# A change to a kernel

A Trainium2 kernel in raw Bass for eight cores. Each change is traced through the code before it is run; then its result is given, and at the end why.

## The inputs

From the reference program:

~~~python
D_MODEL = 1024
BATCH = 8
SEQ = 2048
DEPTH = 1
DEC_BATCH = 128
DEC_SEQ = 4
HG_HEADS = 4
HG_DK = 128
HG_DV = 128
HG_WIDTH = HG_HEADS * HG_DK
GDN_HEADS = 4
GDN_DK = 128
GDN_DV = 128
GDN_QK = GDN_HEADS * GDN_DK
GDN_V = GDN_HEADS * GDN_DV
CONV_W = 4
CONV_CH = 2 * GDN_QK + GDN_V
MEM_LEN = 256
MEM_HEADS = 4
MEM_HD = 128
MEM_WIDTH = MEM_HEADS * MEM_HD
N_BRANCH = 3
FF_RAW = -(-8 * D_MODEL // 3)
FFN_HIDDEN = -(-FF_RAW // 256) * 256
IN_WIDTH = 4 * HG_WIDTH + CONV_CH + GDN_V + 2 * GDN_HEADS + MEM_WIDTH + N_BRANCH * D_MODEL
CHUNK = 64
EPS = 1e-6
F32 = jnp.float32
def setup_inputs(seed: int = 0) -> dict:
    key = jax.random.key(seed)
    ks = iter(jax.random.split(key, 32))
    def nrm(shape, scale):
        return jax.random.normal(next(ks), shape, F32) * scale
    def gain(shape):
        return 1.0 + nrm(shape, 0.05)
    a_log = jnp.log(jax.random.uniform(next(ks), (DEPTH, GDN_HEADS), F32, 1.0, 16.0))
    dtv = jnp.exp(jax.random.uniform(next(ks), (DEPTH, GDN_HEADS), F32,
                                     math.log(1e-3), math.log(1e-1)))
    dt_bias = dtv + jnp.log(-jnp.expm1(-dtv))
    return {
        "x_prompt": nrm((BATCH, SEQ, D_MODEL), 1.0),
        "x_sample": nrm((DEC_BATCH, DEC_SEQ, D_MODEL), 1.0),
        "mem_prompt": nrm((BATCH, MEM_LEN, D_MODEL), 1.0),
        "cache_mem_k": nrm((DEPTH, DEC_BATCH, MEM_LEN, MEM_HEADS, MEM_HD), 1.0),
        "cache_mem_v": nrm((DEPTH, DEC_BATCH, MEM_LEN, MEM_HEADS, MEM_HD), 1.0),
        "state_hgrn": nrm((DEPTH, DEC_BATCH, HG_HEADS, HG_DK, HG_DV), 0.5),
        "state_gdn": nrm((DEPTH, DEC_BATCH, GDN_HEADS, GDN_DK, GDN_DV), 0.1),
        "state_gdn_conv": nrm((DEPTH, DEC_BATCH, CONV_W - 1, CONV_CH), 1.0),
        "hg_lb_logits": nrm((DEPTH + 1, HG_WIDTH), 0.5),
        "g_pre_mix": gain((DEPTH, D_MODEL)),
        "w_in": nrm((DEPTH, D_MODEL, IN_WIDTH), D_MODEL ** -0.5),
        "w_conv": nrm((DEPTH, CONV_W, CONV_CH), 0.5),
        "a_log": a_log,
        "dt_bias": dt_bias,
        "g_hg_out": gain((DEPTH, HG_WIDTH)),
        "g_gdn_out": gain((DEPTH, GDN_DV)),
        "g_mem": gain((DEPTH, D_MODEL)),
        "w_mem_kv": nrm((DEPTH, D_MODEL, 2 * MEM_WIDTH), D_MODEL ** -0.5),
        "w_br_hg": nrm((DEPTH, HG_WIDTH, D_MODEL), HG_WIDTH ** -0.5),
        "w_br_gdn": nrm((DEPTH, GDN_V, D_MODEL), GDN_V ** -0.5),
        "w_br_mem": nrm((DEPTH, MEM_WIDTH, D_MODEL), MEM_WIDTH ** -0.5),
        "w_out": nrm((DEPTH, D_MODEL, D_MODEL), D_MODEL ** -0.5),
        "g_post_mix": gain((DEPTH, D_MODEL)),
        "g_pre_ffn": gain((DEPTH, D_MODEL)),
        "w_ffn_in": nrm((DEPTH, D_MODEL, 2 * FFN_HIDDEN), D_MODEL ** -0.5),
        "w_ffn_out": nrm((DEPTH, FFN_HIDDEN, D_MODEL), FFN_HIDDEN ** -0.5),
        "g_post_ffn": gain((DEPTH, D_MODEL)),
    }
~~~

## The kernel

This version passes the check below. Parts that the changes do not touch are left out, as marked.

~~~python
import numpy as np
import ml_dtypes
import concourse.bass as bass
import concourse.mybir as mybir
from concourse.ap import AP
from concourse.bass_utils import run_bass_kernel_spmd
F32 = mybir.dt.float32
BF16 = mybir.dt.bfloat16
AF = mybir.ActivationFunctionType
ALU = mybir.AluOpType
NCORES = 8
D = 1024
SEQ = 2048
NS = 16
TS = 4
NTOK = SEQ + NS * TS
MEM = 256
FFH = 2816
INW = 7688
EPS = 1e-6
# ... lines 21 to 29 left out
    def up(self, *key):
        self.n += self.step
        if self.filled:
            assert self.count[key] == self.n, (self.sem, key)
        else:
            assert key not in self.count, (self.sem, key)
            self.count[key] = self.n
        return self.sem, self.step
    def at(self, key):
        return self.count[key] if self.filled else 0
# ... lines 40 to 42 left out
    def then_inc(self, sem, step):
        return self
# ... lines 45 to 52 left out
    def wait_ge(self, sig, *key):
        if sig is None:
            return
        value = sig.at(key)
        if self.h is None or value <= self.seen.get(id(sig), 0):
            return
        self.flush()
        self.last = (sig.sem, value)
        self.seen[id(sig)] = value
# ... lines 62 to 70 left out
    def dma(self, out, in_):
        if self.h is None:
            return COUNTING
        self.flush()
        return self.h.dma_start(out=out, in_=in_)
    def mm(self, out, lhsT, rhs, start=True, stop=True):
        if self.h is None:
            return COUNTING
        return self.go(self.h.matmul(out, lhsT=lhsT, rhs=rhs, start=start, stop=stop))
    def tr(self, out, in_, ident):
        if self.h is None:
            return COUNTING
        return self.go(self.h.transpose(out=out, in_=in_, identity=ident))
    def act(self, out, in_, func, **kw):
        if self.h is None:
            return COUNTING
        return self.go(self.h.activation(out=out, in_=in_, func=func, **kw))
    def tt(self, out, in0, in1, op):
        if self.h is None:
            return COUNTING
        return self.go(self.h.tensor_tensor(out=out, in0=in0, in1=in1, op=op))
    def ts(self, out, in0, s1, s2, op0, op1=None):
        if self.h is None:
            return COUNTING
        if op1 is None:
            return self.go(self.h.tensor_scalar(out=out, in0=in0, scalar1=s1, scalar2=None, op0=op0))
        return self.go(self.h.tensor_scalar(out=out, in0=in0, scalar1=s1, scalar2=s2, op0=op0, op1=op1))
    def stt(self, out, in0, scalar, in1, op0, op1):
        if self.h is None:
            return COUNTING
        return self.go(self.h.scalar_tensor_tensor(out=out, in0=in0, scalar=scalar, in1=in1, op0=op0, op1=op1))
    def copy(self, out, in_):
        if self.h is None:
            return COUNTING
        return self.go(self.h.tensor_copy(out=out, in_=in_))
    def memset(self, out, val):
        if self.h is None:
            return COUNTING
        return self.go(self.h.memset(out, val))
# ... lines 110 to 122 left out
    before = e.turn.get(bank, (None,))
# ... lines 124 to 128 left out
        self.off = SB_BASE
        self.n = 0
    def at(self, name, shape, dtype, off):
        per = 2 if dtype == BF16 else 4
        for x in shape[1:]:
            per *= x
        assert off % 32 == 0 and off >= SB_BASE and off + per <= SB_TOP, (name, off, per)
        self.n += 1
        self.off = (off + per + 31) // 32 * 32
        return self.nc.alloc_sbuf_tensor_at("%s_%d" % (name, self.n), list(shape), dtype, offset=off)
    def new(self, name, shape, dtype):
        return self.at(name, shape, dtype, self.off)
# ... lines 141 to 153 left out
def bc_free(t_ap, n):
    ap = [list(x) for x in t_ap.ap]
    if len(ap) >= 2 and ap[-1][1] == 1:
        ap = ap[:-1]
    return AP(t_ap.tensor, t_ap.offset, ap + [[0, n]])
# ... lines 159 to 168 left out
    tt = np.arange(256)[None, :]
# ... lines 170 to 190 left out
def make_level_masks():
    t = np.arange(128)[:, None]
    u = np.arange(128)[None, :]
    ms = []
# ... lines 195 to 198 left out
    return np.concatenate(ms, axis=1).astype(ml_dtypes.bfloat16)
LMASK_ARR = make_level_masks()
TIMES = {
    "period": 28.0,
    "A": (0.0, 2.0, 6.0, 8.0, 10.0, 12.0, 14.0, 17.5, 21.0, 24.5),
    "B": (1.0, 4.0, 10.2, 10.5, 12.5, 14.5),
    "M": (0.0, 2.5, 5.0, 6.4, 8.9, 11.4),
    "M_at": 4.5,
# ... lines 207 to 214 stand in the diff
    "q_at": -3.0,
    "G": (0.0, 2.7),
# ... lines 217 to 246 left out
GTIMES = {
# ... lines 248 to 252 left out
    "P": (-14.3, -12.4, -10.3, -1.1),
    "B": (-97.5, -81.9),
    "N": (-6.4, -1.6, 3.1, 6.5, 8.5),
    "N_at": -114.0,
# ... lines 257 to 262 stand in the diff
    "pe": {},
    "act": {'L': {4: 0.3, 5: 0.4, 0: 1.6, 14: 1.9, 10: 2.2, 1: 2.0}, 'A': {11: 3.1, 6: 2.1, 9: 1.4, 12: 1.5, 1: 0.1}, 'P': {1: 6.1, 3: 1.1, 2: 1.8}, 'G': {2: 1.8, 1: 1.1}, 'R': {5: 0.6, 0: 0.5, 4: 2.9, 7: 2.8}, 'B': {0: 1.0}},
    "dve": {'P': {2: 3.1, 3: 0.1, 1: 1.3, 0: 0.6}, 'A': {1: 0.6, 2: 2.6}, 'L': {11: 2.7, 8: 1.5, 0: 0.3, 14: 0.9}, 'R': {5: 0.8, 2: 1.0, 3: 2.7, 4: 0.2}, 'G': {2: 0.2}},
    "pool": {'B': {0: 2.6, 1: 0.5}, 'A': {9: 2.1, 2: 1.0, 11: 1.1}, 'P': {1: 2.2, 3: 2.8}, 'R': {5: 2.6, 3: 3.3, 4: 1.0, 0: 3.1}, 'L': {2: 0.3, 13: 0.9, 12: 1.4}, 'G': {2: 1.4, 1: 3.6}},
}
def build_program():
    nc = bass.Bass("TRN2", target_bir_lowering=False)
    A = Place(nc)
    def din(name, shape, dt=F32):
        return nc.dram_tensor(name, list(shape), dt, kind="ExternalInput").ap()
    def dout(name, shape, dt=F32):
        return nc.dram_tensor(name, list(shape), dt, kind="ExternalOutput").ap()
    x_prompt = din("x_prompt", [SEQ, D])
    x_sample = din("x_sample", [NS * TS, D])
    mem_prompt = din("mem_prompt", [MEM, D])
# ... lines 278 to 284 left out
    w_hg = din("w_in_hgrn", [128, 8, 2048])
    w_gd = din("w_in_gdn", [128, 4, 8, 512])
    w_ba = din("w_in_gdn_ba", [128, 8, 8])
    w_mq = din("w_in_mem", [128, 8, 512])
# ... lines 289 to 294 left out
    g_mem = din("g_mem", [D])
    w_mem_kv = din("w_mem_kv", [128, 8, 1024])
# ... lines 297 to 303 left out
    w_ffn_out = din("w_ffn_out", [FFH, D])
    g_post_ffn = din("g_post_ffn", [D])
    consts_d = din("consts", [128, NCONST])
# ... lines 307 to 312 stand in the diff
    o_mv = dout("new_mem_v", [MEM, 512])
# ... lines 314 to 321 left out
    PS = [psum[:, 512 * i:512 * i + 512] for i in range(8)]
    PSB = [psum_bf[:, 1024 * i:1024 * i + 1024] for i in range(8)]
    PP = [psum[:, 1024 * i:1024 * i + 1024] for i in range(4)]
    sigs = []
    def sig(name, step=1):
        s = Sig(nc, name, step)
        sigs.append(s)
        return s
    cst = A.new("cst", [128, NCONST], F32)
    lmk = A.new("lmk", [128, 8, 128], BF16)
    ident_bf = A.new("identbf", [128, 128], BF16)
# ... lines 333 to 335 left out
    def C(name, rows=128):
# ... lines 337 to 354 left out
    for name, _, n in VROWS:
# ... lines 356 to 360 left out
    def vc(name, k=0, n=1):
        c0 = VC[name] + k
        return vec[:, c0:c0 + n]
# ... lines 364 to 372 left out
        for name, src, n in VROWS:
# ... lines 374 to 404 left out
    OFF_XNT = A.off
    OFF_OHG = OFF_XNT + 33792
    OFF_OGDN = OFF_OHG + 16896
    OFF_OMEM = OFF_OGDN + 16896
    OFF_MRG = OFF_OMEM + 16896
    OFF_MRG_END = OFF_MRG + 33792
    xnT = A.at("xnT", [128, 8, NTOK], BF16, OFF_XNT)
# ... lines 412 to 422 left out
    wb_ld = [sig("weights_b_k%d" % k, 16) for k in range(8)]
    n_ld = [sig("norm_rows%d" % i, 16) for i in range(3)]
    n_pe = sig("norm_pe")
    n_act = sig("norm_act")
    n_dve = sig("norm_dve")
# ... lines 428 to 435 left out
        for ti in range(N.ntiles):
# ... lines 437 to 440 left out
    def act_norm(e, N):
        def chain(ti):
            rows = rows_of(ti)
            st = lambda c: N.stat[0:rows, c + ti:c + ti + 1]
            e.wait_ge(n_dve, N.tag, "stat0")
            e.wait_ge(n_ld[ti % 3], N.tag, ti)
            if ti >= 2:
                e.wait_ge(n_pe, N.tag, "tr", ti - 2)
            e.act(N.xs[ti % 2][0:rows, :], N.xb[ti % 3][0:rows, :], AF.Square, accum_out=st(0)).then_inc(*n_act.up(N.tag, "sq", ti))
            yield
            e.wait_ge(n_act, N.tag, "sq", ti)
            e.act(st(32), st(0), AF.Ln, scale=1.0 / D, bias=EPS).then_inc(*n_act.up(N.tag, "ln", ti))
            e.wait_ge(n_act, N.tag, "ln", ti)
            e.act(st(64), st(32), AF.Exp, scale=-0.5).then_inc(*n_act.up(N.tag, "rstd", ti))
            yield
        return chain
    def pe_norm(e, N, bank):
        def chain(ti):
            rows = rows_of(ti)
            yield
            yield
            yield
            ps = PSB[bank(n_dve, N.tag, "dst", ti)]
            e.wait_ge(k_dve, "ones")
            e.wait_ge(n_dve, N.tag, "xs", ti)
            for k in range(8):
                t = e.tr(ps[:, k * 128:k * 128 + rows], N.xs[ti % 2][0:rows, k * 128:(k + 1) * 128], ident_bf[0:rows, 0:rows])
            t.then_inc(*n_pe.up(N.tag, "tr", ti))
            yield
            yield
        return chain
    def dve_stat(e, N):
        e.memset(N.stat[:, :], 0.0).then_inc(*n_dve.up(N.tag, "stat0"))
    def dve_norm(e, N, bank_of):
        def chain(ti):
            rows = rows_of(ti)
            yield
            yield
            e.wait_ge(n_act, N.tag, "rstd", ti)
            e.ts(N.xs[ti % 2][0:rows, :], N.xb[ti % 3][0:rows, :], N.stat[0:rows, 64 + ti:65 + ti], None, ALU.mult).then_inc(*n_dve.up(N.tag, "xs", ti))
            yield
            yield
            e.wait_ge(k_dve, "vec")
            e.wait_ge(n_pe, N.tag, "tr", ti)
            ps = PSB[bank_of[N.tag, "dst", ti]]
            e.tt(N.dst[:, :, 128 * ti:128 * ti + rows], ps[:, 0:1024].rearrange("p (k t) -> p k t", k=8)[:, :, 0:rows], bc_free(vc(N.gname, 0, 8), rows), ALU.mult).then_inc(*n_dve.up(N.tag, "dst", ti))
            yield
        return chain
    WG = 256
    Z0 = OFF_OMEM + 16000
# ... lines 491 to 493 left out
    A.off = OFF_OGDN
# ... lines 495 to 497 left out
    wz = A.new("wz", [128, 8, 512], BF16)
    wba = A.new("wba", [128, 8, 8], BF16)
    assert A.off <= Z0
    A.off = Z0
    NX = Norm("x", x_rows, 17, "g_pre_mix", xnT, OFF_OHG)
    assert A.off <= OFF_OGDN
    A.off = Z0
# ... lines 505 to 514 left out
    NT = [[A.new("gNT%d_%d" % (i, c), [128, 4, 128], BF16) for c in range(2)] for i in range(2)]
# ... lines 516 to 518 left out
    A.off = Z1
# ... lines 520 to 525 left out
    A.off = Z2
# ... lines 527 to 535 left out
    zsgS = A.new("gzsgS", [128, 4, 64], F32)
    eGlS = A.new("geGlS", [128, 4, NS], F32)
    gghalf = A.new("gghalf", [128, 1], F32)
# ... lines 539 to 542 left out
    PTF = [PTF0, A.new("gPTF1", [128, 4, 128], BF16)]
# ... lines 544 to 547 left out
    zsg = A.new("gzsg", [128, 4, WG], F32)
# ... lines 549 to 552 left out
    etok = A.new("getok", [128, 2, 8], F32)
# ... lines 554 to 563 left out
    whg = A.at("whg", [128, 8, 2048], BF16, Z1)
    cvs = A.at("gcvs", [128, 12, 64], F32, off_lnv)
    g_pe = sig("gdn_pe")
    g_act = sig("gdn_act")
    g_dve = sig("gdn_dve")
# ... lines 569 to 574 stand in the diff
    g_cvo = [sig("gdn_conv_rows_stored%d" % i, 16) for i in range(2)]
    g_so = sig("gdn_prompt_state_stored", 16)
    GW = [(WG * j, WG, 128, (0, 1), False) for j in range(8)] + [(SEQ, 64, 64, (0,), True)]
# ... lines 578 to 581 left out
    gbk = {}
    def heads(ps, rows, TT):
# ... lines 584 to 601 stand in the diff
    def glate(engine, stream, s):
        return GLAGS[engine].get(stream, {}).get(s, 0.0)
    def gdn_all(e, engine, streams):
        live = {}
        for t, _, (stream, j, s) in sorted((t + glate(engine, x[0], x[2]), n, x) for t, n, x in GSTEPS):
            if stream in streams:
                e.now = t
                if s == 0:
                    live[stream, j] = streams[stream](j)
                next(live[stream, j], None)
        for g in live.values():
            assert next(g, "end") == "end"
    def gdn_bank_end(key):
        name, j, rest = key[0], key[1], key[2:]
# ... lines 616 to 621 stand in the diff
            at = ("dve", "L", 1 + 3 * (rest[0] - 1))
# ... lines 623 to 629 stand in the diff
            at = ("act", "A", rest[0])
        elif name == "cact":
            at = ("dve", "A", 3 + rest[0])
# ... lines 633 to 638 left out
        engine, stream, s = at
        return GAT[stream, j, s] + glate(engine, stream, s)
    def pe_gdn(e):
        rel = {b: (-1000.0, -1000.0) for b in range(8)}
        def bank(sg, *key):
            free = [b for b in range(8) if rel[b][0] <= e.now]
            b = min(free, key=lambda x: (rel[x][1], x))
            end = gdn_bank_end(key)
            rel[b] = (end, end + 3)
            gbk[key] = b
            e.wait_ge(*turn(e, b, sg, *key))
            return PS[b]
# ... lines 651 to 656 stand in the diff
            ps = bank(g_act, "aexp", j)
# ... lines 658 to 665 left out
        def st_g(j):
# ... lines 667 to 670 left out
            for c in cs:
                ts = slice(c * TT, (c + 1) * TT)
# ... lines 673 to 682 left out
        def st_a(j):
# ... lines 684 to 732 left out
            yield
# ... lines 734 to 739 stand in the diff
            for c in cs:
# ... lines 741 to 766 left out
        def st_l(j):
# ... lines 768 to 778 left out
            for k in range(1, K):
# ... lines 780 to 792 left out
                for c in cs:
# ... lines 794 to 802 left out
                    m.then_inc(*g_pe.up("P", j, k, c))
                    yield
        def st_r(j):
# ... lines 806 to 819 stand in the diff
                e.wait_ge(g_dve, "kbg", j, c)
# ... lines 821 to 824 left out
            if not is_s:
                for c in cs:
# ... lines 827 to 833 left out
                    for h in range(4):
                        e.mm(ps[0:TT, h * 128:(h + 1) * 128], PTF[c][0:TT, h, 0:TT], vbt[g][c][0:TT, h, :], start=True, stop=False)
# ... lines 836 to 845 stand in the diff
# ... lines 846 to 853 left out
# ... lines 854 to 861 stand in the diff
                e.wait_ge(g_act, "sq2", j, c)
                e.mm(ps[:, 0:4 * TT], ones_bf[:, :], gsq2[:, c, :, 0:TT]).then_inc(*g_pe.up("nm", j, c))
# ... lines 864 to 870 stand in the diff
            ps = PS[gbk["aexp", j]]
# ... lines 872 to 880 left out
        def st_g(j):
# ... lines 882 to 899 left out
        def st_a(j):
# ... lines 901 to 958 left out
# ... lines 959 to 964 stand in the diff
        def st_l(j):
            (tok0, W, TT, cs, is_s) = GW[j]
            K = 2 if is_s else 7
            yield
            for k in range(1, K):
                nxt = k % 2
                yield
                for c in cs:
# ... lines 973 to 976 left out
                    if k < K - 1:
                        dst = PTb[nxt][c]
                    else:
                        dst = PTF[c]
# ... lines 981 to 984 left out
        def st_r(j):
            (tok0, W, TT, cs, is_s) = GW[j]
            def zt(p):
                e.wait_ge(g_pe, "z", j, p)
                if j > 0:
                    e.wait_ge(g_pool, "og", j - 1, GW[j - 1][3][-1])
                e.act(zsg[:, 2 * p:2 * p + 2, 0:W], two(PS[gbk["zs", j, p]], W), AF.Tanh, scale=0.5).then_inc(*g_act.up("zt", j, p))
# ... lines 992 to 995 left out
            if not is_s:
                for c in cs:
# ... lines 998 to 1001 left out
                    if c == 0:
                        zt(0)
                    yield
                    if c == 0:
# ... lines 1006 to 1013 stand in the diff
                e.act(gsq2[:, c, :, 0:TT], PS[gbk["t1", j, c]][:, 0:4 * TT].rearrange("p (h t) -> p h t", h=4), AF.Square).then_inc(*g_act.up("sq2", j, c))
# ... lines 1015 to 1023 left out
        def st_c(_):
            e.wait_ge(k_dve, "vec")
            e.act(gnA[:, :], vec[0:4, VC["a_log"]:VC["a_log"] + 1], AF.Exp).then_inc(*g_act.up("nA"))
# ... lines 1027 to 1033 stand in the diff
            e.wait_ge(g_act, "aexp", j)
            e.ts(gab[:, :, 0:W], gab[:, :, 0:W], 1e38, None, ALU.min).then_inc(*g_dve.up("cap", j))
# ... lines 1036 to 1071 left out
        def st_a(j):
# ... lines 1073 to 1113 left out
            if j > 0:
# ... lines 1115 to 1120 stand in the diff
            for c in cs:
# ... lines 1122 to 1174 left out
        def st_r(j):
            (tok0, W, TT, cs, is_s) = GW[j]
            g = j % 2
            def zs(p):
                e.wait_ge(g_act, "zt", j, p)
                e.stt(zsg[:, 2 * p:2 * p + 2, 0:W], zsg[:, 2 * p:2 * p + 2, 0:W], 1.0, two(PS[gbk["zs", j, p]], W), ALU.add, ALU.mult).then_inc(*g_dve.up("zs", j, p))
            yield
            if not is_s:
                for c in cs:
# ... lines 1184 to 1189 left out
                    e.tt(gSbf[:, :, :], gtmp[:, :, :], sv, ALU.add).then_inc(*g_dve.up("Sb", j, c))
                    e.tt(gS32[:, :, :], gtmp[:, :, :], sv, ALU.add).then_inc(*g_dve.up("S", j, c))
                    if c == 0:
# ... lines 1193 to 1202 stand in the diff
                e.wait_ge(g_act, "r2", j, c)
                e.stt(gln2[:, c, :, 0:TT], PS[gbk["t1", j, c]][:, 0:4 * TT].rearrange("p (h t) -> p h t", h=4), gghalf[:, 0:1], gln2[:, c, :, 0:TT], ALU.mult, ALU.mult).then_inc(*g_dve.up("t1", j, c))
            yield
        def st_c(_):
# ... lines 1207 to 1215 left out
            e.ts(wcv[:, :, :].rearrange("p j k -> p (j k)"), vc("w_conv", 0, 48), 0.5, None, ALU.mult).then_inc(*g_dve.up("wcv"))
            e.wait_ge(g_dve, "wcv")
            e.tt(dgw[:, :, :], AP(ident_bf, 0, [[128, 128], [0, 48], [1, 128]]), AP(wcv, 0, [[48, 128], [1, 48], [0, 128]]), ALU.mult).then_inc(*g_dve.up("dgw"))
# ... lines 1219 to 1225 stand in the diff
            for i in range(4):
                e.dma(wqkv[:, g, 2 * i:2 * i + 2, :], w_gd[:, g, 2 * i:2 * i + 2, :]).then_inc(*wa_ld[g].up("gdn", i))
        pool_masks(e)
        def st_g(j):
# ... lines 1230 to 1234 left out
            for c in cs:
                e.wait_ge(g_dve, "D1a", j, c)
                e.tt(D1[c][0:TT, :, 0:TT], D1[c][0:TT, :, 0:TT], negb, ALU.add).then_inc(*g_pool.up("D1", j, c))
            if j == 0:
# ... lines 1239 to 1245 stand in the diff
            yield
# ... lines 1247 to 1252 left out
        def st_a(j):
            (tok0, W, TT, cs, is_s) = GW[j]
            def sq(qk):
# ... lines 1256 to 1313 left out
        def st_p(j):
            (tok0, W, TT, cs, is_s) = GW[j]
            N = NT[j % 2]
            for c in cs:
                idb = AP(ident_bf, 0, [[128, TT], [0, 4], [1, TT]])
                e.wait_ge(g_dve, "NT", j, c)
                e.tt(N[c][0:TT, :, 0:TT], N[c][0:TT, :, 0:TT], idb, ALU.add).then_inc(*g_pool.up("NTI", j, c))
            yield
        def st_l(j):
# ... lines 1323 to 1335 stand in the diff
        e.dma(o_gdn_p, gS32[:, :, :]).then_inc(*g_so.up("S"))
    WH = 256
    OFF_MERGE_TH = Z1 + 24576 + 18432
    SQ2 = 128.0 ** -0.5
    A.off = OFF_MRG
# ... lines 1341 to 1354 left out
    A.off = OFF_KEEP_END
# ... lines 1356 to 1361 left out
    wq = A.at("wmq", [128, 8, 512], BF16, OFF_MERGE_TH)
# ... lines 1363 to 1366 left out
    off_khtS = A.off
# ... lines 1368 to 1376 stand in the diff
    qTs = A.new("mqTs", [128, 4, 64], BF16)
# ... lines 1378 to 1384 left out
    A.off = OFF_CT
# ... lines 1386 to 1397 left out
    memnT = A.at("memnT", [128, 8, MEM], BF16, OFF_OGDN)
    mxb = [A.new("mxb%d" % i, [128, D], F32) for i in range(2)]
    kvo = A.at("mkvo", [128, 2, 2, 512], F32, A.off - 8192)
# ... lines 1401 to 1407 stand in the diff
    h_pool = sig("hgrn_pool")
    h_so = sig("hgrn_prompt_state_stored", 16)
    m_pe = sig("mem_pe")
    m_act = sig("mem_act")
    m_dve = sig("mem_dve")
    m_kvo = [sig("mem_%s_stored" % s, 16) for s in "kv"]
    m_ld = [sig("mem_rows_loaded%d" % i, 16) for i in range(2)]
    m_kv = sig("mem_kv_weights_loaded", 16)
    m_wq = sig("mem_q_weights_loaded", 16)
# ... lines 1417 to 1424 left out
    def mix_order():
        steps = []
        def put(t, *step):
            steps.append((t, len(steps), step))
        period = TIMES["period"]
        for stream, start in (("A8", TIMES["A8_at"]), ("K", TIMES["K_at"]), ("a", TIMES["a_at"]), ("q", TIMES["q_at"])):
# ... lines 1431 to 1440 left out
        for stream in "GHkv":
# ... lines 1442 to 1444 left out
        for stream in ("g", "ge", "h", "he", "m", "ve"):
# ... lines 1446 to 1451 left out
    mbk = {}
# ... lines 1453 to 1456 left out
    def run_mix(e, engine, table):
        order = sorted((t + late(engine, stream, s), n, (stream, i, s)) for t, n, (stream, i, s) in MIX)
        for t, _, (stream, i, s) in order:
            f = table.get(stream)
            if f is not None:
                e.now = t
                f(i, s)
    def hw(j):
        return (256 * j, 256, j % 2) if j < 8 else (SEQ, 64, 1)
    def gdn_done(e):
        e.wait_ge(g_pool, "og", 7, 1)
        e.wait_ge(g_act, "r2", 7, 1)
# ... lines 1469 to 1474 stand in the diff
        e.wait_ge(g_so, "S")
# ... lines 1476 to 1479 left out
    def pe_mix(e):
        rel = {b: (-100.0, -100.0) for b in RING}
        def bank(by, sg, *key):
            engine, stream, i, s = by
            end = AT[stream, i, s] + late(engine, stream, s)
            free = [b for b in RING if rel[b][0] <= e.now and (b != 6 or not (TIMES["k_at"] < end and e.now < TIMES["ve_at"]))]
            b = min(free, key=lambda x: (rel[x][1], x))
            rel[b] = (end, end + 3)
            mbk[key] = b
            e.wait_ge(*turn(e, b, sg, *key))
            return PS[b]
# ... lines 1491 to 1529 left out
        def hb(n, s):
# ... lines 1531 to 1565 left out
            elif s == 4:
                ps = bank(("act", "B", n, 4), h_act, "ln", n)
# ... lines 1568 to 1597 stand in the diff
                for h in range(4):
                    for k in range(8):
                        e.wait_ge(m_wq, 7)
# ... lines 1601 to 1745 left out
    def act_mix(e):
# ... lines 1747 to 1781 left out
        def hb(n, s):
# ... lines 1783 to 1797 left out
            elif s == 4:
# ... lines 1799 to 1801 left out
                e.act(hln[:, :], PS[mbk["ln", n]][:, :], AF.Ln, scale=1.0 / 128, bias=EPS).then_inc(*h_act.up("ln", n))
# ... lines 1803 to 1829 stand in the diff
                    e.wait_ge(m_pe, "s", ti - 1, 1)
                e.wait_ge(m_pe, "q", ti)
                e.act(mqT[:, :, :], PS[mbk["q", ti]][:, :].rearrange("p (h t) -> p h t", h=4), AF.Copy, scale=SQ2).then_inc(*m_act.up("q", ti))
# ... lines 1833 to 1847 left out
        def mq(_, s):
# ... lines 1849 to 1887 left out
    def dve_mix(e):
# ... lines 1889 to 1932 left out
        def hb(n, s):
# ... lines 1934 to 1948 left out
            elif s == 5:
# ... lines 1950 to 1953 left out
# ... lines 1954 to 1973 stand in the diff
                    e.wait_ge(m_pe, "s", ti, p)
                    e.nmax(mnmx[:, ti, 2 * p:2 * p + 2], two(PS[mbk["E", ti, p]], 256)).then_inc(*m_dve.up("mx", ti, p))
# ... lines 1976 to 1983 left out
        def gu(u, s):
# ... lines 1985 to 2030 left out
        def ms(_, s):
# ... lines 2032 to 2035 left out
            elif s == 1:
# ... lines 2037 to 2039 left out
                for h in range(4):
                    t = e.ts(sP[:, h, :], sPf[:, h, :], mrd[0:64, 0, h:h + 1], None, ALU.mult)
                t.then_inc(*s_dve.up("P"))
        def mve(_, s):
# ... lines 2044 to 2055 stand in the diff
            if s == 7:
# ... lines 2057 to 2116 left out
        def he(_, s):
# ... lines 2118 to 2121 left out
        def mk(u, s):
# ... lines 2123 to 2126 left out
        def mv(u, s):
# ... lines 2128 to 2139 stand in the diff
        e.wait_ge(s_pool, "DM0")
        run_mix(e, "pool", {"A": ha, "g": gi, "G": gu, "H": hu, "he": he, "k": mk, "v": mv})
        pool_merge_weights(e)
    def sp_mix(e):
        def load(v):
            if v > 1:
                e.wait_ge(s_st[v % 2], v - 2)
            e.dma(s0f[v % 2][:, :, :, :], st_gdn_in[v] if v < 8 else st_hg_in[v - 8]).then_inc(*s_f[v % 2].up(v))
        def store(v):
# ... lines 2149 to 2156 stand in the diff
        e.wait_ge(m_dve, "Vsb", 1)
        e.dma(o_mk.rearrange("(mt p) c -> p mt c", p=128), kvo[:, 0, :, :]).then_inc(*m_kvo[0].up("k"))
        e.dma(o_mv.rearrange("(mt p) c -> p mt c", p=128), kvo[:, 1, :, :]).then_inc(*m_kvo[1].up("v"))
# ... lines 2160 to 2166 left out
    A.off = OFF_MRG_END
# ... lines 2168 to 2211 left out
        for j, (fc, t0, W) in enumerate(MG):
# ... lines 2213 to 2219 left out
        for j, (fc, t0, W) in enumerate(MG):
# ... lines 2221 to 2246 left out
        for j, (fc, t0, W) in enumerate(MG):
# ... lines 2248 to 2264 left out
    A.off = OFF_HNT_END
# ... lines 2266 to 2270 left out
    A.off = OFF_HNT_END
# ... lines 2272 to 2274 left out
    A.off = OFF_WO + 16384
# ... lines 2276 to 2318 left out
        for _ in ffn:
# ... lines 2320 to 2371 left out
        for ti in range(17):
# ... lines 2373 to 2380 left out
        for ti in range(17):
# ... lines 2382 to 2385 left out
    A.off = OFF_H_END
# ... lines 2387 to 2391 left out
    A.off = SB_BASE
# ... lines 2393 to 2650 left out
    R = res.results
# ... lines 2652 to 2654 left out
    mk = np.stack([R[c]["new_mem_k"].reshape(MEM, 4, 128) for c in range(NCORES)], 0)[None]
# ... lines 2656 to 2663 left out
~~~

## The check

Each version is built for the chip and then run in the instruction-level simulator with its race detector on. The run must end, and the outputs must be finite and agree with the reference within bounds. A version can fail by a data race, a semaphore race, a deadlock, NaN or inf, wrong values, a read of memory that it has not written, or a refusal by the build. The simulator fills memory that was never written with NaN and refuses most reads of bytes that still belong to an earlier tile.

## Change 1, to the kernel above

~~~diff
--- before.py
+++ after.py
@@ -207,8 +207,8 @@
     "M_pitch": 14.6,
     "A8": (0.0, 1.2, 3.2, 5.2, 7.2, 9.2, 11.2, 13.2, 15.2, 18.2),
     "A8_at": -29.4,
-    "K": (-0.2, 3.4, 8.4, 12.4, 16.4),
-    "K_at": -27.0,
+    "K": (-14.0,),
+    "K_at": 0.0,
     "a": (-0.6, 5.5),
     "a_at": -5.4,
     "q": (-5.4,),
@@ -257,6 +257,8 @@
     "N_pitch": 5.4,
     "N2_at": -65.2,
     "N2_pitch": 9.1,
+    "ends": (0.0, 0.0, 0.0, 0.0, 0.0, 0.0, 0.0, 0.0, 0.0, 0.0, 0.0, 0.0, 0.0, 0.0, 0.0, 0.0, 0.0, 0.0, 0.0, 0.0, 0.0, 0.0, 0.0, 0.0),
+    "K": (495.0, 505.0, 545.0, 550.0),
     "C": (-113.2, -105.4, -76.1, -32.8),
 }
 GLAGS = {
@@ -307,6 +309,9 @@
     lmask_d = din("lmasks", [128, 1024], BF16)
     w_ffn_in_h = nc.dram_tensor("w_ffn_in_h", [22, 128, 8, 2, 128], BF16, kind="Internal").ap()
     w_ffn_out_h = nc.dram_tensor("w_ffn_out_h", [22, 128, D], BF16, kind="Internal").ap()
+    w_hg_h = nc.dram_tensor("w_hg_h", [8, 128, 2048], BF16, kind="Internal").ap()
+    w_kv_h = nc.dram_tensor("w_kv_h", [8, 128, 1024], BF16, kind="Internal").ap()
+    w_mq_h = nc.dram_tensor("w_mq_h", [8, 128, 512], BF16, kind="Internal").ap()
     y_prompt = dout("y_prompt", [SEQ, D])
     y_sample = dout("y_sample", [NS * TS, D])
     o_mk = dout("new_mem_k", [MEM, 512])
@@ -569,6 +574,7 @@
     g_pool = sig("gdn_pool")
     c_in = sig("ffn_in_cast", 16)
     c_out = sig("ffn_out_cast", 16)
+    c_mix = sig("second_stage_weights_cast", 16)
     g_wz = sig("gdn_z_weights_loaded", 16)
     g_ba = sig("gdn_gate_weights_loaded", 16)
     g_crow = sig("gdn_conv_rows_loaded", 16)
@@ -584,18 +590,23 @@
         return ps[0:rows, :].rearrange("p (h t) -> p h t", h=4)[:, :, 0:TT]
     def two(ps, W):
         return ps[:, :].rearrange("p (c t) -> p c t", c=2)[:, :, 0:W]
+    GENDS = (0, 1, 7, 8)
     def gdn_order():
         steps = []
         for stream in "LRGAPB":
             for j in range(len(GW)):
+                at = GTIMES["period"] * j
+                if j in GENDS:
+                    at += GTIMES["ends"][4 * "LRGAPB".index(stream) + GENDS.index(j)]
                 for s, t in enumerate(GTIMES[stream]):
-                    steps.append((GTIMES["period"] * j + t, len(steps), (stream, j, s)))
+                    steps.append((at + t, len(steps), (stream, j, s)))
         for ti in range(NX.ntiles):
             for s, t in enumerate(GTIMES["N"]):
                 at = GTIMES["N_at"] + GTIMES["N_pitch"] * ti if ti < 2 else GTIMES["N2_at"] + GTIMES["N2_pitch"] * (ti - 2)
                 steps.append((at + t, len(steps), ("N", ti, s)))
-        for s, t in enumerate(GTIMES["C"]):
-            steps.append((t, len(steps), ("C", 0, s)))
+        for stream in "CK":
+            for s, t in enumerate(GTIMES[stream]):
+                steps.append((t, len(steps), (stream, 0, s)))
         return steps
     GSTEPS = gdn_order()
     GAT = {step: t for t, _, step in GSTEPS}
@@ -616,6 +627,12 @@
         if name == "x":
             at = ("dve", "N", 4)
             j = rest[0]
+        elif name == "m":
+            at = ("dve", "K", 1)
+            j = 0
+        elif name == "kvo":
+            at = ("act", "K", 2 + j)
+            j = 0
         elif name in ("T", "P"):
             at = ("dve" if name == "T" and rest[1] == 1 else "act", "L", 2 + 3 * (rest[0] - 1) + rest[1])
         elif name == "V":
@@ -623,7 +640,7 @@
         elif name == "vn":
             at = ("act", "R", 1 + 2 * rest[0])
         elif name == "zs":
-            at = ("dve", "R", 1 + rest[0] if j < 8 else 1)
+            at = ("dve", "R", 1 + rest[0]) if j < 8 else ("dve", "A", 12)
         elif name == "S":
             at = ("dve", "R", 2 + 2 * rest[0])
         elif name == "cx":
@@ -651,6 +668,15 @@
         def norm_bank(sg, *key):
             bank(sg, *key)
             return gbk[key]
+        def zproj(j, p):
+            (tok0, W, TT, cs, is_s) = GW[j]
+            ps = bank(g_dve, "zs", j, p)
+            e.wait_ge(g_wz, 3)
+            for hh in range(2):
+                h = 2 * p + hh
+                for k in range(8):
+                    m = e.mm(ps[:, hh * 256:hh * 256 + W], wz[:, k, h * 128:(h + 1) * 128], xnT[:, k, tok0:tok0 + W], start=(k == 0), stop=(k == 7))
+            m.then_inc(*g_pe.up("z", j, p))
         def st_b(j):
             (tok0, W, TT, cs, is_s) = GW[j]
             e.wait_ge(n_dve, "x", "dst", min(2 * j + 1, 16))
@@ -734,6 +760,28 @@
             qs(1)
             yield
             yield
+            if is_s:
+                zproj(j, 0)
+                zproj(j, 1)
+            yield
+        def st_k(_):
+            yield
+            for ti in range(2):
+                bank(n_dve, "m", "dst", ti)
+                e.wait_ge(n_dve, "m", "xs", ti)
+                for k in range(8):
+                    m = e.tr(PSB[gbk["m", "dst", ti]][:, k * 128:(k + 1) * 128], mxs[ti][:, k * 128:(k + 1) * 128], ident_bf[:, :])
+                m.then_inc(*n_pe.up("m", "tr", ti))
+            yield
+            e.wait_ge(n_dve, "m", "dst", 1)
+            for mt in range(2):
+                for i in range(2):
+                    ps = bank(m_act, "kvo", mt, i)
+                    for k in range(8):
+                        e.wait_ge(m_kv, 7)
+                        m = e.mm(ps[:, :], memnT[:, k, mt * 128:(mt + 1) * 128], wkv[:, k, i * 512:(i + 1) * 512], start=(k == 0), stop=(k == 7))
+                    m.then_inc(*m_pe.up("kvo", mt, i))
+                yield
         def st_p(j):
             (tok0, W, TT, cs, is_s) = GW[j]
             e.wait_ge(g_dve, "kn", j)
@@ -806,14 +854,6 @@
             (tok0, W, TT, cs, is_s) = GW[j]
             K = 2 if is_s else 7
             g = j % 2
-            def zproj(p):
-                ps = bank(g_dve, "zs", j, p)
-                e.wait_ge(g_wz, 3)
-                for hh in range(2):
-                    h = 2 * p + hh
-                    for k in range(8):
-                        m = e.mm(ps[:, hh * 256:hh * 256 + W], wz[:, k, h * 128:(h + 1) * 128], xnT[:, k, tok0:tok0 + W], start=(k == 0), stop=(k == 7))
-                m.then_inc(*g_pe.up("z", j, p))
             for c in cs:
                 ps = bank(g_act, "nw", j, c)
                 e.wait_ge(g_act, "P", j, K - 1, c)
@@ -836,10 +876,10 @@
                         m = e.mm(ps[0:TT, h * 128:(h + 1) * 128], nwT[c][:, h, 0:TT], gSbf[:, h, :], start=False, stop=True)
                     m.then_inc(*g_pe.up("u", j, c))
                     if c == 0:
-                        zproj(0)
+                        zproj(j, 0)
                     yield
                     if c == 0:
-                        zproj(1)
+                        zproj(j, 1)
                     oT = bank(g_dve, "t1", j, c)
                     e.wait_ge(g_act, "vn", j, c)
                     e.wait_ge(g_dve, "Aqk", j, c)
@@ -854,8 +894,6 @@
                     m.then_inc(*g_pe.up("o", j, c))
                     yield
             else:
-                zproj(0)
-                zproj(1)
                 return
             for c in cs:
                 ps = bank(g_act, "ln2", j, c)
@@ -864,7 +902,7 @@
             yield
             yield
             yield
-        gdn_all(e, "pe", {"L": st_l, "R": st_r, "G": st_g, "A": st_a, "P": st_p, "B": st_b, "N": pe_norm(e, NX, norm_bank)})
+        gdn_all(e, "pe", {"L": st_l, "R": st_r, "G": st_g, "A": st_a, "P": st_p, "B": st_b, "N": pe_norm(e, NX, norm_bank), "K": st_k})
     def act_gdn(e):
         def st_b(j):
             (tok0, W, TT, cs, is_s) = GW[j]
@@ -959,6 +997,28 @@
             rq(1)
             yield
             yield
+            if is_s:
+                for p in range(2):
+                    e.wait_ge(g_pe, "z", j, p)
+                    e.act(zsgS[:, 2 * p:2 * p + 2, :], two(PS[gbk["zs", j, p]], W), AF.Tanh, scale=0.5).then_inc(*g_act.up("zt", j, p))
+            yield
+        def st_k(_):
+            e.wait_ge(n_dve, "m", "stat0")
+            for ti in range(2):
+                e.wait_ge(m_ld[ti], ti)
+                e.act(mxs[ti][:, :], mxb[ti][:, :], AF.Square, accum_out=mstat[:, 0, ti:ti + 1]).then_inc(*n_act.up("m", "sq", ti))
+            e.wait_ge(n_act, "m", "sq", 1)
+            e.act(mstat[:, 1, :], mstat[:, 0, :], AF.Ln, scale=1.0 / D, bias=EPS).then_inc(*n_act.up("m", "ln"))
+            e.wait_ge(n_act, "m", "ln")
+            e.act(mstat[:, 2, :], mstat[:, 1, :], AF.Exp, scale=-0.5).then_inc(*n_act.up("m", "rstd"))
+            yield
+            yield
+            for mt in range(2):
+                for i in range(2):
+                    e.wait_ge(n_dve, "m", "xs", 1)
+                    e.wait_ge(m_pe, "kvo", mt, i)
+                    e.act(kvo[:, i, mt, :], PS[gbk["kvo", mt, i]][:, :], AF.Copy).then_inc(*m_act.up("kvo", mt, i))
+                yield
         def st_p(j):
             for s in range(4):
                 yield
@@ -1006,8 +1066,6 @@
                         zt(1)
                     yield
             else:
-                zt(0)
-                zt(1)
                 return
             for c in cs:
                 e.wait_ge(g_pe, "o", j, c)
@@ -1027,7 +1085,7 @@
             yield
             act_consts(e)
             yield
-        gdn_all(e, "act", {"L": st_l, "R": st_r, "G": st_g, "A": st_a, "P": st_p, "B": st_b, "N": act_norm(e, NX), "C": st_c})
+        gdn_all(e, "act", {"L": st_l, "R": st_r, "G": st_g, "A": st_a, "P": st_p, "B": st_b, "N": act_norm(e, NX), "C": st_c, "K": st_k})
     def dve_gdn(e):
         def st_b(j):
             (tok0, W, TT, cs, is_s) = GW[j]
@@ -1115,6 +1173,32 @@
                 e.wait_ge(g_pe, "ktr", j - 1)
             e.tt(knT[:, :, 0:W], cact[:, 4:8, 0:W], glnv[:, :, 0:W], ALU.mult).then_inc(*g_dve.up("kn", j))
             yield
+            if is_s:
+                for p in range(2):
+                    e.wait_ge(g_act, "zt", j, p)
+                    z = zsgS[:, 2 * p:2 * p + 2, :]
+                    e.stt(z, z, 1.0, two(PS[gbk["zs", j, p]], W), ALU.add, ALU.mult).then_inc(*g_dve.up("zs", j, p))
+                e.wait_ge(g_dve, "zs", j, 1)
+                e.ts(zsgS[:, :, :], zsgS[:, :, :], gghalf[:, 0:1], None, ALU.mult).then_inc(*g_dve.up("zsg", j))
+            yield
+        def st_k(_):
+            e.wait_ge(g_pe, "c", 8, 5)
+            e.memset(mstat[:, :, :], 0.0).then_inc(*n_dve.up("m", "stat0"))
+            for ti in range(2):
+                e.wait_ge(n_act, "m", "rstd")
+                e.ts(mxs[ti][:, :], mxb[ti][:, :], mstat[:, 2, ti:ti + 1], None, ALU.mult).then_inc(*n_dve.up("m", "xs", ti))
+            yield
+            for ti in range(2):
+                e.wait_ge(n_pe, "m", "tr", ti)
+                ps = PSB[gbk["m", "dst", ti]][:, :].rearrange("p (k t) -> p k t", k=8)
+                e.tt(memnT[:, :, 128 * ti:128 * ti + 128], ps, bc_free(vc("g_mem", 0, 8), 128), ALU.mult).then_inc(*n_dve.up("m", "dst", ti))
+            yield
+            for mt in range(2):
+                e.wait_ge(g_pe, "Gbc", 8, 0)
+                e.wait_ge(g_act, "etok", 8)
+                e.wait_ge(m_act, "kvo", mt, 1)
+                e.copy(Vsb[:, mt, :], kvo[:, 1, mt, :]).then_inc(*m_dve.up("Vsb", mt))
+                yield
         def st_p(j):
             (tok0, W, TT, cs, is_s) = GW[j]
             g = j % 2
@@ -1193,10 +1277,6 @@
                         zs(1)
                     yield
             else:
-                zs(0)
-                zs(1)
-                e.wait_ge(g_dve, "zs", j, 1)
-                e.ts(zsgS[:, :, :], zsg[:, :, 0:W], gghalf[:, 0:1], None, ALU.mult).then_inc(*g_dve.up("zsg", j))
                 return
             yield
             for c in cs:
@@ -1219,7 +1299,7 @@
             yield
             dve_bounds(e)
             yield
-        gdn_all(e, "dve", {"L": st_l, "R": st_r, "G": st_g, "A": st_a, "P": st_p, "B": st_b, "N": dve_norm(e, NX, gbk), "C": st_c})
+        gdn_all(e, "dve", {"L": st_l, "R": st_r, "G": st_g, "A": st_a, "P": st_p, "B": st_b, "N": dve_norm(e, NX, gbk), "C": st_c, "K": st_k})
     def pool_gdn(e):
         e.dma(wba[:, :, :], w_ba).then_inc(*g_ba.up("ba"))
         for g in range(3):
@@ -1239,7 +1319,12 @@
                 for i in range(4):
                     e.dma(wz[:, 2 * i:2 * i + 2, :], w_gd[:, 3, 2 * i:2 * i + 2, :]).then_inc(*g_wz.up(i))
                 e.dma(crow[:, :, :, :], st_conv_in).then_inc(*g_crow.up("crow"))
-            for k in range(max(3 * j - 3, 0), min(3 * j, 22)):
+            if 1 <= j <= 4:
+                for k in (2 * j - 2, 2 * j - 1):
+                    e.dma(w_hg_h[k], w_hg[:, k, :]).then_inc(*c_mix.up("hg", k))
+                    e.dma(w_kv_h[k], w_mem_kv[:, k, :]).then_inc(*c_mix.up("kv", k))
+                    e.dma(w_mq_h[k], w_mq[:, k, :]).then_inc(*c_mix.up("mq", k))
+            for k in range(max(4 * j - 12, 0), min(4 * j - 8, 22)):
                 e.dma(w_ffn_in_h[k], w_ffn_in[k]).then_inc(*c_in.up(k))
                 e.dma(w_ffn_out_h[k], w_ffn_out[128 * k:128 * k + 128, :]).then_inc(*c_out.up(k))
             yield
@@ -1323,13 +1408,20 @@
             if GW[j][4]:
                 e.wait_ge(g_pe, "qs", 8, 1, 1)
                 e.wait_ge(g_dve, "kn", 8)
+                e.wait_ge(c_mix, "mq", 7)
                 for k in range(8):
-                    e.dma(whg[:, k, :], w_hg[:, k, :]).then_inc(*wb_ld[k].up("hgrn"))
+                    e.dma(whg[:, k, :], w_hg_h[k]).then_inc(*wb_ld[k].up("hgrn"))
+                e.wait_ge(g_pe, "z", 8, 1)
+                for k in range(8):
+                    e.dma(wkv[:, k, :], w_kv_h[k]).then_inc(*m_kv.up(k))
             yield
         gdn_all(e, "pool", {"L": st_l, "R": st_r, "G": st_g, "A": st_a, "P": st_p})
     def sp_gdn(e):
         e.wait_ge(g_act, "cvo", 7, 5)
         e.dma(o_conv_p, cvp[:, :, :]).then_inc(*g_cvo[0].up(7))
+        e.wait_ge(g_pe, "c", 8, 5)
+        for ti in range(2):
+            e.dma(mxb[ti][:, :], mem_prompt[128 * ti:128 * ti + 128, :]).then_inc(*m_ld[ti].up(ti))
         e.wait_ge(g_act, "cvo", 8, 5)
         e.dma(o_conv_s, cvs[:, :, :]).then_inc(*g_cvo[1].up(8))
         e.wait_ge(g_dve, "S", 7, 1)
@@ -1368,9 +1460,9 @@
     khtS = A.new("hkhtS", [64, 4, 128], BF16)
     vS = A.new("hvS", [64, 512], BF16)
     thgS = A.new("hthgS", [128, 4, 64], F32)
+    mqT = A.new("mqT", [128, 4, 128], BF16)
     KT = A.new("mKT", [128, 4, MEM], BF16)
     Vsb = A.new("mVsb", [128, 2, 512], BF16)
-    mqT = A.new("mqT", [128, 4, 128], BF16)
     mP = A.new("mP", [128, 4, MEM], BF16)
     mPT = A.at("mPT", [128, 8, 128], BF16, A.off - 2048)
     mO = A.new("mO", [128, 512], BF16)
@@ -1401,7 +1493,8 @@
     mxs = [A.new("mxs%d" % i, [128, D], BF16) for i in range(2)]
     mstat = A.new("mstat", [128, 3, 2], F32)
     assert A.off <= OFF_OMEM
-    wkv = A.at("wkv", [128, 8, 1024], BF16, OFF_OMEM)
+    wkv = A.at("wkv", [128, 8, 1024], BF16, A.off)
+    assert A.off <= Z0
     h_pe = sig("hgrn_pe")
     h_act = sig("hgrn_act")
     h_dve = sig("hgrn_dve")
@@ -1469,6 +1562,8 @@
         e.wait_ge(g_pe, "nm", 7, 1)
         e.wait_ge(g_dve, "zsg", 8)
         e.wait_ge(g_act, "zt", 8, 1)
+        e.wait_ge(m_act, "kvo", 1, 1)
+        e.wait_ge(m_dve, "Vsb", 1)
         e.wait_ge(g_pe, "z", 8, 1)
         e.wait_ge(g_cvo[0], 7)
         e.wait_ge(g_cvo[1], 8)
@@ -1568,30 +1663,13 @@
                 e.wait_ge(h_act, "sq", n)
                 e.mm(ps[:, :], ones_bf[:, :], hsq[:, :]).then_inc(*h_pe.up("nm", n))
         def kv(_, s):
-            if s == 1:
-                for ti in range(2):
-                    bank(("dve", "K", 0, 1), n_dve, "m", "dst", ti)
-                    e.wait_ge(n_dve, "m", "xs", ti)
+            for p in range(2):
+                ps = bank(("act", "K", 0, 0), m_act, "KT", p)
+                for hh in range(2):
+                    h = 2 * p + hh
                     for k in range(8):
-                        m = e.tr(PSB[mbk["m", "dst", ti]][:, k * 128:(k + 1) * 128], mxs[ti][:, k * 128:(k + 1) * 128], ident_bf[:, :])
-                    m.then_inc(*n_pe.up("m", "tr", ti))
-            elif s == 2:
-                e.wait_ge(n_dve, "m", "dst", 1)
-                for p in range(2):
-                    ps = bank(("act", "K", 0, 2), m_act, "KT", p)
-                    for hh in range(2):
-                        h = 2 * p + hh
-                        for k in range(8):
-                            e.wait_ge(m_kv, 7)
-                            m = e.mm(ps[:, 256 * hh:256 * hh + 256], wkv[:, k, h * 128:(h + 1) * 128], memnT[:, k, :], start=(k == 0), stop=(k == 7))
-                    m.then_inc(*m_pe.up("KT", p))
-            elif s >= 3:
-                mt = s - 3
-                for i in range(2):
-                    ps = bank(("act", "K", 0, s), m_act, "kvo", mt, i)
-                    for k in range(8):
-                        m = e.mm(ps[:, :], memnT[:, k, mt * 128:(mt + 1) * 128], wkv[:, k, i * 512:(i + 1) * 512], start=(k == 0), stop=(k == 7))
-                    m.then_inc(*m_pe.up("kvo", mt, i))
+                        m = e.mm(ps[:, 256 * hh:256 * hh + 256], wkv[:, k, h * 128:(h + 1) * 128], memnT[:, k, :], start=(k == 0), stop=(k == 7))
+                m.then_inc(*m_pe.up("KT", p))
         def mp(ti, s):
             if s == 0:
                 ps = bank(("act", "M", ti, 0), m_act, "q", ti)
@@ -1803,27 +1881,9 @@
                 e.wait_ge(h_act, "ln", n)
                 e.act(hln[:, :], hln[:, :], AF.Exp, scale=-0.5).then_inc(*h_act.up("rstd", n))
         def kv(_, s):
-            if s == 0:
-                e.wait_ge(n_dve, "m", "stat0")
-                for ti in range(2):
-                    e.wait_ge(m_ld[ti], ti)
-                    if ti:
-                        e.wait_ge(n_act, "m", "sq", 0)
-                    e.act(mP[:, :, :].rearrange("p h m -> p (h m)"), mxb[ti][:, :], AF.Square, accum_out=mstat[:, 0, ti:ti + 1]).then_inc(*n_act.up("m", "sq", ti))
-                e.wait_ge(n_act, "m", "sq", 1)
-                e.act(mstat[:, 1, :], mstat[:, 0, :], AF.Ln, scale=1.0 / D, bias=EPS).then_inc(*n_act.up("m", "ln"))
-                e.wait_ge(n_act, "m", "ln")
-                e.act(mstat[:, 2, :], mstat[:, 1, :], AF.Exp, scale=-0.5).then_inc(*n_act.up("m", "rstd"))
-            elif s == 2:
-                for p in range(2):
-                    e.wait_ge(m_pe, "KT", p)
-                    e.act(KT[:, 2 * p:2 * p + 2, :], two(PS[mbk["KT", p]], 256), AF.Copy).then_inc(*m_act.up("KT", p))
-            elif s >= 3:
-                mt = s - 3
-                for i in range(2):
-                    e.wait_ge(n_dve, "m", "xs", 1)
-                    e.wait_ge(m_pe, "kvo", mt, i)
-                    e.act(kvo[:, i, mt, :], PS[mbk["kvo", mt, i]][:, :], AF.Copy).then_inc(*m_act.up("kvo", mt, i))
+            for p in range(2):
+                e.wait_ge(m_pe, "KT", p)
+                e.act(KT[:, 2 * p:2 * p + 2, :], two(PS[mbk["KT", p]], 256), AF.Copy).then_inc(*m_act.up("KT", p))
         def mp(ti, s):
             if s == 0:
                 if ti > 0:
@@ -1954,20 +2014,6 @@
                 e.wait_ge(m_kvo[0], "k")
                 e.wait_ge(m_kvo[1], "v")
                 e.tt(ohgT[:, :, 128 * n:128 * n + 128], hln[:, :].rearrange("p (h t) -> p h t", h=4), thg_2[g][:, :, 128 * ti:128 * ti + 128], ALU.mult).then_inc(*h_dve.up("o", n))
-        def kv(_, s):
-            if s == 0:
-                for ti in range(2):
-                    e.wait_ge(n_act, "m", "rstd")
-                    e.ts(mxs[ti][:, :], mxb[ti][:, :], mstat[:, 2, ti:ti + 1], None, ALU.mult).then_inc(*n_dve.up("m", "xs", ti))
-            elif s == 1:
-                for ti in range(2):
-                    e.wait_ge(n_pe, "m", "tr", ti)
-                    src = PSB[mbk["m", "dst", ti]][:, :].rearrange("p (k t) -> p k t", k=8)
-                    e.tt(memnT[:, :, 128 * ti:128 * ti + 128], src, bc_free(vc("g_mem", 0, 8), 128), ALU.mult).then_inc(*n_dve.up("m", "dst", ti))
-            elif s >= 3:
-                mt = s - 3
-                e.wait_ge(m_act, "kvo", mt, 1)
-                e.copy(Vsb[:, mt, :], kvo[:, 1, mt, :]).then_inc(*m_dve.up("Vsb", mt))
         def mp(ti, s):
             if s == 1:
                 for p in range(2):
@@ -2044,12 +2090,11 @@
             e.wait_ge(s_pe, "pv", 7)
             e.ts(omemT[:, :, SEQ:SEQ + 64], PS[6][:, 0:256].rearrange("p (h t) -> p h t", h=4), 0.5, None, ALU.mult).then_inc(*s_dve.up("oms"))
         gdn_done(e)
-        e.memset(mstat[:, :, :], 0.0).then_inc(*n_dve.up("m", "stat0"))
         e.memset(mden[:, :, :], 0.0)
         e.ts(hghalf[:, :], vc("g_hg", 0, 4), 0.25, None, ALU.mult).then_inc(*h_dve.up("ghalf"))
         e.memset(hS32[:, :, :], 0.0)
         e.memset(hSbf[:, :, :], 0.0).then_inc(*h_dve.up("S00"))
-        run_mix(e, "dve", {"A": ha, "a": hs, "B": hb, "K": kv, "M": mp, "G": gu, "ge": ge, "H": hu, "he": he, "k": mk, "m": ms, "ve": mve})
+        run_mix(e, "dve", {"A": ha, "a": hs, "B": hb, "M": mp, "G": gu, "ge": ge, "H": hu, "he": he, "k": mk, "m": ms, "ve": mve})
     def pool_mix(e):
         def ha(j, s):
             tok0, W, g = hw(j)
@@ -2128,12 +2173,10 @@
             if u < 6:
                 load_c(10 + u)
         gdn_done(e)
-        for k in range(8):
-            e.dma(wkv[:, k, :], w_mem_kv[:, k, :]).then_inc(*m_kv.up(k))
         for v in range(2):
             load_b(v)
         for k in range(8):
-            e.dma(wq[:, k, :], w_mq[:, k, :]).then_inc(*m_wq.up(k))
+            e.dma(wq[:, k, :], w_mq_h[k]).then_inc(*m_wq.up(k))
         for i in range(2):
             m = e.memset(DM[i][:, :, :, :], 0.0)
         m.then_inc(*s_pool.up("DM0"))
@@ -2149,8 +2192,6 @@
             e.wait_ge(s_dve, "S0u", v, 1)
             e.dma(o_gdn_s[v] if v < 8 else o_hg_s[v - 8], s0f[v % 2][:, :, :, :]).then_inc(*s_st[v % 2].up(v))
         gdn_done(e)
-        for ti in range(2):
-            e.dma(mxb[ti][:, :], mem_prompt[128 * ti:128 * ti + 128, :]).then_inc(*m_ld[ti].up(ti))
         load(0)
         load(1)
         e.wait_ge(m_act, "kvo", 1, 1)
~~~

### Trace

1. The hunks, in order:
   - `TIMES["K"]` goes to one step at -14. `GTIMES` gets `"ends"` (24 zeros) and `"K"` (four times, 495 to 550).
   - DRAM scratch `w_hg_h`, `w_kv_h`, `w_mq_h`; semaphore `c_mix`.
   - `gdn_order` adds stream K. `gdn_bank_end` gets "m", "kvo" and a new "zs" end for j = 8.
   - `zproj` is lifted out of `st_r`. For window 8 it runs in `st_a` on PE, with tanh and stt on ACT and DVE writing `zsgS`.
   - `st_k` on PE, ACT and DVE: memory norm, transposes, K and V rows, `Vsb`.
   - Pool: casts for windows 1 to 4, a new FFN cast range, `whg` from scratch, `wkv` load after "z".
   - SP: `mxb` loads move into the first stage.
   - Layout: `mqT` before `KT`; `wkv` at `A.off` rather than `OFF_OMEM`.
   - `gdn_done` gains two waits. The mix `kv` keeps only KT; the DVE `kv`, a memset, the `wkv` load and the `mxb` loads go.

2. The layout in bytes from `OFF_OGDN`. `OFF_OMEM` is +16896 and `Z0` is +32896. `wqkv` (3 x 8 x 512 BF16) takes 24576, `wz` 8192 and `wba` 128: 32896 in all, exactly `Z0`, so they lie at 0, 24576 and 32768. The memory tiles: `memnT` 0 to 4096, `mxb` to 12288 (`kvo` on the same bytes), `mxs` to 16384, `mstat` to 16416 with padding. `wkv` is 16384 bytes, 16416 to 32800. `assert A.off <= Z0` holds with 96 bytes left. So `wkv` covers the tail of `wqkv`, all of `wz` and 32 bytes of `wba`.

3. Are old readers of these bytes finished? SP does `e.wait_ge(g_pe, "c", 8, 5)` before loading `mxb`, and DVE does the same before the `mstat` memset. "c" 8,5 is on the last of the projections that read `wqkv`, all on the same PE. The Trainium skill's tensor-engine page states that matmuls start and end in program order, so the count covers them. The `wkv` DMA waits `e.wait_ge(g_pe, "z", 8, 1)`, the last use of `wz`. The gate product using `wba` is in `st_b` of window 8, timed far earlier on PE. This closes, given the queue order by time.

4. The scratch casts. Windows 1 to 4 cast k = 0,1; 2,3; 4,5; 6,7, each with hg, kv and mq: 24 increments of 16, 384 in all. The Pool waits `(c_mix, "mq", 7)`, key number 24, so the value is the whole 384, with no partial count. `w_kv_h` and `w_mq_h` are read later on the same Pool queue, behind that wait. The skill's DMA page puts casting DMAs on GpSimd, and these are there.

5. The FFN range `max(4*j-12,0)` to `min(4*j-8,22)`: j = 0 to 2 empty, j = 3 gives 0..3, j = 4 gives 4..7, j = 7 gives 16..19, j = 8 gives 20 and 21. All 22 are cast once, in rising order, so keys and counts stay aligned.

6. Generator lengths, since `assert next(g, "end") == "end"` allows no more yields than steps. K has four steps. PE yields 1 + 1 + 2, ACT 1 + 1 + 2, DVE 1 + 1 + 2: four each. `("act", "K", 2 + j)` with key ("kvo", mt, i) gives steps 2 and 3. For stream A PE, ACT and DVE each gain one yield and the bank end is step 12. The tuple of A is left out; the unchanged `GLAGS["act"]["A"]` has an entry for 12, which fits thirteen steps or more.

7. The norm chain. DVE memsets `mstat` and signals "stat0", then waits "rstd". ACT waits "stat0" and `m_ld`, squares into `mxs[0]` and `mxs[1]` (distinct, so the old wait between the two is unneeded), then Ln and Exp with waits. DVE scales into `mxs` after "rstd", behind both Squares. PE transposes after "xs", DVE writes `memnT` after "tr". Does DVE wait on ACT while ACT waits on DVE? The memset precedes DVE's wait, so the block itself has no cycle.

8. `kvo` shares bytes with `mxb`. ACT waits `(n_dve, "m", "xs", 1)`, after DVE's last read of `mxb`. ACT's own Squares precede "rstd". SP's stores come after `gdn_done` and waits for "kvo" and "Vsb". This holds.

9. `Vsb` is now written inside the first stage, 1024 bytes higher than before. Which first-stage tile lies there is left out. DVE waits `(g_pe, "Gbc", 8, 0)` and `(g_act, "etok", 8)`, waits that name the last readers of something in the gate chain. `mqT` and `KT` are written only in the mix, after `gdn_done`.

10. KT products now follow the kvo ones. `ohgT` is guarded by `m_kvo`; previously that wait came after KT as well. Tile `ohgT` lies over `memnT`, and its last 480 bytes over `wkv`. Can DVE write `ohgT` before PE has read `memnT` for KT? The DVE write of block n follows ACT's "rstd", which follows PE's "nm" n. KT sits at -14 on PE, before block B work. PE completes in order, so KT's reads are done. `omemT` writes need attention results, which PE produces behind KT. Closed by the chain through "nm".

11. Window 8 z. PE has `g_wz` and xnT waits from earlier. ACT writes tanh to `zsgS`, not `zsg`, so the wait on Pool's "og" 7 that went with `zt` is not needed. DVE's stt has one PSUM input and one SBUF input, which the PSUM page allows. The wait on "zs" 8,1 precedes the final scaling. `gdn_done` still waits "zsg" and "zt". The PSUM turn of "zs" is released by DVE as before.

12. A cycle over the Pool? PE at K step 2 waits `m_kv` 7, which the Pool issues in `st_l` of window 8 after "z" 8,1. "z" is in A of window 8, which needs no K result. A cycle would need a Pool step in front of that issue that depends on PE work behind K step 2. Period and L and R times are left out, so neither such a step nor a missing free bank in `bank` is shown.

13. The waits removed with the mix blocks: "stat0", the `m_ld` waits and "xs" all reappear in `st_k`. PE waited `m_kv` 7 and "m dst" 1 before kvo, so KT needs neither again. In the mix, `AT["K", 0, 0]` matches the single step. The names `mxb`, `wkv` and `m_kv` are closures, defined before the stage functions can use them.

14. Weighing: no printed line leaves an access unordered. The riskiest new access is `ohgT` over `memnT` and the head of `wkv`, closed by PE order through "nm" and "rstd". What remains open is `Vsb` over an unprinted tile, a possible race, and the hand-set K times, a possible deadlock. The forecast is a pass.

Verdict before the run: it passes the check (chance of passing: 70 in 100).

### Result

The version failed with a data race.

~~~text
RaceCondition: Single-core race (core 0)
WRITE(wkv_162_204) without proper synchronization with prior op READ(wz_13_55) which is PE instruction #3839, but this WRITE is only synchronized with PE instructions through #3786. The current op is SDMA packets on SWDGE queue 0 (qPoolDynamic) engines 0,1,2,3,4,5,6,7,8,9,10,11,12,13,14,15 (#111 on engine 0).
Prior Instruction I-4188 :  PE Matmult out=[dt.float32@psum_set+3072:[[4096, 128], [1, 256]]] in=[dt.bfloat16@xnT_7_49_set+1792:[[16896, 128], [1, 256]], dt.bfloat16@wz_13_55_set:[[4096, 128], [1, 128]]] start_tensor_calc=True stop_tensor_calc=False tile_size=(128, 128) tile_position=(0, 0) 
Current Instruction I-15786 :  PL DMACopy out=[dt.bfloat16@wkv_162_204_set+3072:[[8192, 128], [1, 1024]]] in=[dt.bfloat16@w_kv_h_set+393216:[[1024, 128], [1, 1024]]] queue=qPoolDynamic mode=Copy oob_is_err=True cce_op=AluOpType.bypass single_packet=False ant_dge_precooked=False  update:S[mem_kv_weights_loaded]+=16
~~~

## Trying a fix

The current op is a Pool-queue DMA: `wkv` offset 3072 is k = 3. The prior one is PE #3839, reading `wz` at offset 0 with `xnT` tokens from 1792. That is window 7, head 0, k = 0, the first matmul of `zproj(7, 0)`. The DMA is ordered only behind PE #3786. The change moved the window 8 products into `st_a`, which PE reaches before `st_r` of window 7, so "z", 8, 1 is no longer the last use of `wz`; step 3 takes it for that. A repair can wait for "z", 7, 1 too. On the Pool that wait would stand in step 0 of L for window 8, possibly in front of Pool work that window 7 needs. SP does not produce for window 7, and the scratch is already BF16, so SP can load `wkv` behind both z counts and the casts. In `gdn_done`, "nm", 7, 1 already covers window 7.

~~~diff
--- before.py
+++ after.py
@@ -1412,7 +1412,4 @@
                 for k in range(8):
                     e.dma(whg[:, k, :], w_hg_h[k]).then_inc(*wb_ld[k].up("hgrn"))
-                e.wait_ge(g_pe, "z", 8, 1)
-                for k in range(8):
-                    e.dma(wkv[:, k, :], w_kv_h[k]).then_inc(*m_kv.up(k))
             yield
         gdn_all(e, "pool", {"L": st_l, "R": st_r, "G": st_g, "A": st_a, "P": st_p})
@@ -1425,4 +1422,9 @@
         e.wait_ge(g_act, "cvo", 8, 5)
         e.dma(o_conv_s, cvs[:, :, :]).then_inc(*g_cvo[1].up(8))
+        e.wait_ge(c_mix, "mq", 7)
+        e.wait_ge(g_pe, "z", 8, 1)
+        e.wait_ge(g_pe, "z", 7, 1)
+        for k in range(8):
+            e.dma(wkv[:, k, :], w_kv_h[k]).then_inc(*m_kv.up(k))
         e.wait_ge(g_dve, "S", 7, 1)
         e.dma(o_gdn_p, gS32[:, :, :]).then_inc(*g_so.up("S"))
~~~

Both z counts lie behind every read of `wz`, and the whole `c_mix` total covers the scratch rows. `m_kv` still gets eight increments from one queue, and PE waits for all of them. The new risk is a deadlock if PE reaches step 2 of K before `zproj(7, 1)`; the R times are left out, but 545 is late. A fault around `Vsb` may still be hidden, so a pass is likely rather than sure. Chance of passing: 77 in 100.

The patched version passed the check.

The run confirms that `wkv` loaded behind both z counts is ordered after the reads of `wz`; the patched version was not run on a chip. The patch cures the fault and keeps the early load, but moves it to SP, behind the `"cvo"`, 8, 5 wait and in front of the `o_gdn_p` store. The Pool queue was the other place; the doubt about window 7 work behind it there guessed at left-out lines.

## Why change 1 failed

A wait on a `g_pe` count covers only PE work issued up to that count, whatever window number its key carries. The order of issue comes from the sort by time in `gdn_all`, not from the window number.

In the passing kernel the `wkv` load followed `gdn_done`, whose wait on `"nm"`, 7, 1 comes after both window 7 projections in `st_r`. `wkv` overlapped `wz` there too.

A chip would be exposed as well: the Trainium skill's overview says that engines synchronise only through semaphores, so the DMA may replace weights before PE reads them. Chip result: not run.

The trace in hindsight. Step 3 went wrong. It said of `"z"`, 8, 1: "the last use of `wz`", and closed "given the queue order by time" without comparing the two streams, although the diff had just put the two projections in different ones.

The printed code gave reason to doubt it. `gdn_all` sorts all streams by time. Stream B runs at -97.5 and -81.9 against each window's own zero, so windows can overlap deeply (the period is not printed). The new code also writes `zsgS` and drops the wait on Pool's `"og"` of the previous window, as it would if window 8 ran ahead. Step 11 saw that, rightly found the wait unneeded, and drew no conclusion about the order of the two projections.

Step 14's claim that no printed line leaves an access unordered is therefore false. Its two open doubts, `Vsb` over an unprinted tile and the K times, concern lines that the patched version leaves as they were, and it passed.

To carry over. When a projection moves to another stream of a time-sorted schedule and a buffer reuse waits on its highest-numbered window, check which window's read is issued last on that engine; the count covers only what was issued before it.
